# A change to a kernel

A Trainium2 kernel in raw Bass. Each change is traced through the code before it is run; then its result is given, and at the end why.

## The inputs

From the reference program:

~~~python
D_MODEL = 1024
BATCH = 1
SEQ = 256
DEPTH = 1
MIX = D_MODEL // 2
GM_CHUNK = 128
GM_GROUPS = 4
GM_GW = MIX // GM_GROUPS
CONV_WIDTH = 4
LRU_BLOCKS = 8
LRU_BW = MIX // LRU_BLOCKS
LRU_C = 8.0
N_HEADS = 8
HEAD_DIM = MIX // N_HEADS
N_KV = 2
HPG = N_HEADS // N_KV
CMP_LEN = 32
CMP_STRIDE = 16
SLC_LEN = 64
SLC_TOPN = 8
WIN = 512
Q_BLOCK = 128
NSA_Q = N_HEADS * HEAD_DIM
NSA_KV = N_KV * HEAD_DIM
POOL_WINDOWS = (2, 4, 8, 16)
POOL_GROUPS = len(POOL_WINDOWS)
POOL_GW = MIX // POOL_GROUPS
N_BRANCH = 4
N_GROUPS = 4
EXPERTS_PER_GROUP = 4
N_EXPERTS = N_GROUPS * EXPERTS_PER_GROUP
EXPERT_TOPK = 2
D_EXPERT = D_MODEL // 2
EPS = 1e-6
NEG_INF = -1e30
FORCE_SCORE = 1e6
IN_SPLITS = (MIX, MIX, MIX, MIX, NSA_Q, 6 * NSA_KV, 3 * N_HEADS, MIX, N_BRANCH * D_MODEL)
N_IN = sum(IN_SPLITS)
_gather_bg = jax.vmap(jax.vmap(_gather_blocks))
DEPTH_2 = 2
CHUNK = 64
HEAD_DIM_2 = 64
NORM_EPS = 1e-6
D_RWKV = D_MODEL // 2
N_RWKV_HEADS = D_RWKV // HEAD_DIM_2
D_CONV = D_MODEL // 2
def setup_inputs(seed=0):
    out = dict(first_inputs(seed))
    for name, value in second_inputs(seed + 1).items():
        if name != "x":
            out[name + "_2"] = value
    return out
def setup_inputs(seed=0):
    import zlib
    import numpy as np
    out = dict(_drawn_inputs(seed))
    spreads = {}
    factors = {'gm_norm_g': 8.0,
     'gm_b': 2.703,
     'lru_ba': 8.0,
     'lru_bx': 8.0,
     'cmp_pe': 8.0,
     'pool_scale': 2.914,
     'router_b_expert': 4.842,
     'a_lnx_g_2': 4.844,
     'a_lnx_b_2': 3.607,
     'b_ln_g_2': 3.477,
     'b_ln_b_2': 3.665,
     'c_q_norm_g_2': 7.591,
     'c_k_norm_g_2': 8.0,
     'router_b_group': 8.0}
    for name, (base, spread) in spreads.items():
        noise = np.random.default_rng([zlib.crc32(name.encode()), seed]).standard_normal(out[name].shape)
        drawn = base * np.exp(spread * noise) if base else spread * noise
        out[name] = jnp.asarray(drawn.astype(out[name].dtype))
    for name, factor in factors.items():
        out[name] = (out[name] * factor).astype(out[name].dtype)
    return out
~~~

## The kernel

This version passes the check below. Parts that the changes do not touch are left out, as marked.

~~~python
import numpy as np
import concourse.bass as bass
from concourse import mybir
from contextlib import ExitStack
FP32 = mybir.dt.float32
BF16 = mybir.dt.bfloat16
F32R = mybir.dt.float32r
ACT = mybir.ActivationFunctionType
ALU = mybir.AluOpType
AX = mybir.AxisListType
P = 128
D = 1024
T = 256
KD = D // P
# ... lines 15 to 17 left out
UNIT = 2048
UC = UNIT // KD
SPLIT = 3
RING = 5
# ... lines 22 to 26 left out
N_CMP = 15
# ... lines 28 to 38 left out
ARENA = 26368
SIDES_2 = ["gu", "kk", "kn", "bo"] + ["f"] + [f"hs{n}" for n in range(8)]
SCALE = HD ** -0.5
N_GRP = 4
GRP_STEPS = N_EXP // N_GRP * D_EXP // UC
MOE_STEPS = N_GRP * GRP_STEPS
N_TILES = N_GRP + 1
# ... lines 46 to 51 stand in the diff
        table[name] = (at, width)
        at += width
# ... lines 54 to 72 left out
def constants():
# ... lines 74 to 91 left out
    first = (i[:, None] // 2 == i[None, :] // 2) & (i[:, None] < i[None, :])
# ... lines 93 to 106 left out
BRANCH = 8
SQUARE = 4
BR_ORDER = (0, 3, 2, 1)
FILL = [unit for n in BR_ORDER[:2] for unit in [("mg", 4 * n + j) for j in range(4)] + [("br", 2 * n), ("br", 2 * n + 1)]] + \
    [("mg", 4 * n + j) for n in (1, 2) for j in range(4)] + [("br", 2 * n + half) for n in BR_ORDER[2:] for half in range(2)]
ITEMS = [unit + (part,) for unit in FILL for part in range(2)]
# ... lines 113 to 115 left out
MG_ITEMS = [i for i, (kind, n, part) in enumerate(ITEMS) if kind == "mg" or n // 2 in SPLIT_BR]
# ... lines 117 to 128 left out
def gated_units(gate, up, down):
    g = gate.reshape(2, 4, P, -1, UC)
    u = up.reshape(2, 4, P, -1, UC)
    both = np.stack([g, u], 4).transpose(3, 0, 2, 1, 4, 5).reshape(-1, 2, P, UNIT)
# ... lines 133 to 137 left out
def step_units(gate, up, down):
    g = gate.reshape(2, 4, P, -1, UC)
    u = up.reshape(2, 4, P, -1, UC)
    both = np.stack([g, u], 4).transpose(3, 0, 2, 1, 4, 5).reshape(-1, 2, P, UNIT)
# ... lines 142 to 144 left out
def pack(parts, given):
    out = np.zeros((P, sum(w for _, w in parts)), np.float32)
    table, _ = offsets(parts)
# ... lines 148 to 158 left out
def lay_out(a):
    a = {k: np.asarray(v) for k, v in a.items()}
    w_in = a["w_in"][0]
    first = np.concatenate([w_in[:, :3328], w_in[:, 3352:]], 1)
# ... lines 163 to 216 left out
def build(nc, x, gains, stream, small_1, cmp_w1, small_2, consts, slots, out):
    extra = 3 * (SPARSE_STEPS - MOE_STEPS)
    n_units = stream.shape[0] + extra
    with ExitStack() as ctx:
# ... lines 221 to 223 left out
        def S(name):
            if name not in sems:
                sems[name] = ctx.enter_context(nc.semaphore("s_" + name))
            return sems[name]
        with nc.sbuf_tensor("ring_lo", [P, RING, UNIT], F32R) as ring_lo:
            pass
        ring = sb("ring", [P, RING, UNIT])
        con = sb("con", [P, W_C])
        with nc.sbuf_tensor("late_1", [P, DEAD_1], F32R) as late_1:
            pass
        sm1 = sb("sm1", [P, W_1])
        sm2 = sb("sm2", [P, W_2])
        X = sb("X", [P, TT, D])
        with nc.sbuf_tensor("cmp_area", [P, 2 * 32 * HD], FP32) as cmp_area:
# ... lines 238 to 249 stand in the diff
        tiny = sb("tiny", [P, 256])
        overflow = sb("overflow", [P, 1], mybir.dt.int32)
        with nc.sbuf_tensor("arena", [P, ARENA], FP32) as arena:
            pass
        with nc.sbuf_tensor("arena_r", [P, ARENA], F32R) as arena_r:
            pass
        w_a = sb("w_a", [P, SPLIT, 2, UNIT], F32R)
        with nc.sbuf_tensor("xg", [P, 2, 2, KD, P], F32R) as xg:
            pass
        with nc.sbuf_tensor("h_route", [P, KD, T], FP32) as h_route:
# ... lines 260 to 262 left out
        with nc.sbuf_tensor("hid_m", [P, 2, 2, 2, P], F32R) as hid_m, nc.sbuf_tensor("place_m", [P, N_GRP, T], F32R) as place_m:
            pass
        hid_2 = sb("hid_2", [P, 2, 2, 2, T], F32R)
        with nc.sbuf_tensor("y_2", [P, 2, D], F32R) as y_2:
            pass
        F = sb("F", [P, TT, D])
        with nc.sbuf_tensor("junk", [P, TT, 2 * D], BF16) as junk:
            pass
        with nc.sbuf_tensor("ST", [P, TT, N_SLOT], F32R) as ST, nc.sbuf_tensor("sil_m", [P, UC], FP32) as sil_m, \
                nc.sbuf_tensor("mid_m", [P, 2, UC], FP32) as mid_m:
            pass
        sil = sb("sil", [P, TT, UC])
        hid = sb("hid", [P, 2, TT, UC])
        spare = sb("spare", [P, D // 2])
        h_hi, h_lo = h_2[:, 0, :, :], h_2[:, 1, :, :]
        bank = [ctx.enter_context(nc.psum_tensor(f"bank{n}", [P, 512], FP32)) for n in range(8)]
# ... lines 279 to 288 left out
        def tiles(ap, n):
            return ap.rearrange("p (m t) -> p m t", m=n)
# ... lines 291 to 344 left out
        g_max, k_max, rank, slot, g_ofs, m1, m2, w1, w2, g_sum = (cut(2) for _ in range(10))
        g_exp, key, one_g, in_g, o1, o2, rest, tmp_8 = (tiles(cut(8), 2) for _ in range(8))
        before = cut(4)
# ... lines 348 to 405 left out
        ss_p, ss_n, rp, rn, ss_t = small(200, 4), small(204, 2), small(206, 2), small(208, 2), small(210, 2)
# ... lines 407 to 412 left out
        FULL, unit = {}, 0
# ... lines 414 to 431 left out
        D_UNITS = {"proj": 0, "w_out": PROJ_1 + BRANCH, "moe": PROJ_1 + BRANCH + SQUARE}
# ... lines 433 to 441 left out
        STEPS = {"moe": SPARSE_STEPS, "ffn0": FFN_STEPS, "ffn1": FFN_STEPS, "ffn2": FFN_STEPS, "ffn3": FFN_STEPS}
        GU0, SPLIT0, SLOT, PREV = {}, {}, {}, {}
# ... lines 444 to 469 left out
        LO = {}
# ... lines 471 to 475 left out
        RELEASE = dict(LO)
# ... lines 477 to 483 left out
        for unit in (FULL["vs"][1] - 1, FULL["vw"][1] - 1):
# ... lines 485 to 488 left out
        def w_slot(unit):
            s = SLOT[unit]
            return w_a[:, s, :, :] if s < SPLIT else w_b[:, s - SPLIT, :, :]
        def place_A(name, s):
            return 3 * s - 1 if s else 0
# ... lines 494 to 522 left out
        def ab_at(part):
            return len(MG_ITEMS) + len(OUT_HI) + len(AB_SPLIT) + AB_PARTS.index(part) + 1
        ab_hi, ab_lo = (tiles(arena_r[:, n * KD * T:(n + 1) * KD * T], KD) for n in range(2))
        def ab_split(n):
            i, unit = AB_SPLIT.index(n), FULL[f"ab{n}"][1] - 1
            at = (2 * KD * T, phase, phase + 5 * MT * T)[i]
            return unit, arena_r[:, at:at + UNIT], len(MG_ITEMS) + len(OUT_HI) + i + 1
# ... lines 530 to 535 stand in the diff
                return name, n
            return (FOLLOW[name], n - 3 * STEPS[name]) if name in FOLLOW else None
        TURN0, HI0, H32, n_turn, n_hi, n_32 = {}, {}, {}, 0, 0, 0
        for name in ("proj", "moe", "ffn0", "ab", "ffn1", "ffn2", "c", "ffn3"):
# ... lines 540 to 545 left out
        SUMS = {"moe": ("w_out", "add"), "ffn0": ("moe", "first"), "ab": ("ffn0", "half"), "ffn1": ("ab_out", "whole"),
                "ffn2": ("ffn1", "half"), "c": ("ffn2", "half"), "ffn3": ("c_out", "whole"), "end": ("ffn3", "half")}
        SIDE_BEFORE = {"moe": "wx1"}
        def turn_bank(name, t, half):
            return 4 + 2 * t + half if name == "moe" else 2 * t + half
        FIRST_SPLIT = {"moe": "moe", "ffn1": "ffn1", "ffn3": "ffn3"}
# ... lines 552 to 558 stand in the diff
            return half_sums(name, t) is not None or (SUMS[name][1] == "whole" and t == 1)
        def scaled_rows(name, t, half):
# ... lines 561 to 563 left out
        GAIN_POST = {name: len(NORMS) - 1 + n for n, name in enumerate(["ffn0"] + POSTS)}
        def sums_ready(name, t):
            of = SUMS[name][0]
            if name == "ffn0":
                return "scattered", last_scattered(t, 1)
# ... lines 569 to 574 stand in the diff
            wide = UNIT // k // 2
            src, low = (r[:, unit % RING, :].rearrange("p (k n) -> p k n", k=k)[:, :, part * wide:(part + 1) * wide] for r in (ring, ring_lo))
# ... lines 577 to 598 left out
        for steps in (("one_g", "rt_1", "rank_read", "rt_2", "w_6", "over_ok", "rc_ok"), ("gain_row", "lg_0", "lg_1", "ranked", "rc_full", "placed"),
                      ("rt_e", "rt_e", "place_ok"), ("lam_abs", "lam_u", "log_a", "e_ok"), ("w_half", "lam_z", "lam_l"),
                      ("f_abs", "f_one", "f_ratio"), ("f_exp", "f_log"), ("ln_conv", "ln_centered", "ln_scaled"), ("ln_mean", "ln_sq", "ln_root"),
                      ("biases", "shift_6", "gate_in", "shift_3")):
# ... lines 603 to 606 left out
        def _(sp):
            group = []
            def unit_at(u):
# ... lines 610 to 615 left out
                if not group:
                    sp.wait_ge(S("route_dve"), AT["over_ok"])
# ... lines 618 to 620 left out
            def load(u):
                if u >= RING:
                    name, count = RELEASE.get(u - RING, ("unit_used", u - RING + 1))
                    sp.wait_ge(S(name), count)
                sp.dma_start(ring[:, u % RING, :], unit_at(u)).then_inc(S(f"unit{u % RING}"), 16)
            def load_gain(row, place):
                sp.dma_start(G[:, place, :], gains[row:row + 1, :].to_broadcast([P, D])).then_inc(S(f"gain{place}"), 16)
            sp.dma_start(X[:, 0, :], x[0:P, :]).then_inc(S("x"), 16)
            sp.dma_start(X[:, 1, :], x[P:T, :]).then_inc(S("x2"), 16)
            for u in range(2):
                load(u)
            sp.dma_start(sm1[:, :], small_1[:, :]).then_inc(S("sm1"), 16)
            load(2)
            sp.dma_start(con[:, P:W_C], consts[:, P:W_C]).then_inc(S("con"), 16)
# ... lines 635 to 641 stand in the diff
                if u == D_UNITS["w_out"] + SQUARE - 1:
                    sp.wait_ge(S("y_b"), 1)
                    load_gain(NB["moe"], 1)
                if u in gain_at:
# ... lines 646 to 651 stand in the diff
                    if name != "moe":
                        sp.wait_ge(S("x_new"), 4 * (NB[name] - 1))
                        load_gain(GAIN_POST[name], 0)
                load(u)
                if u == D_UNITS["moe"]:
                    sp.dma_start(slot_no, slots[:, :]).then_inc(S("slot_no"), 16)
            for t in range(TT):
                for half in range(2):
                    d = slice(512 * half, 512 * half + 512)
                    sp.wait_ge(S("x_new"), new_rows("end", t, half))
                    sp.dma_start(out[t * P:(t + 1) * P, d], X[:, t, d]).then_inc(S("stored"), 16)
            sp.wait_ge(S("stored"), 64)
        @block.gpsimd
        def _(pool):
# ... lines 666 to 677 left out
            def post_power(name):
                kind = SUMS[name][1]
                for t in range(TT):
                    if kind in ("half", "whole"):
                        pool.wait_ge(S("ss_p"), 4 * POSTS.index(name) + 2 * t + 2)
# ... lines 683 to 691 left out
            def pre_power(name, t):
                pool.wait_ge(S("ss_n"), 2 * NB[name] + t + 1)
                if name in ("moe", "ab", "c"):
                    two_sums(rn[:, t:t + 1], ss_h, t, EPS).then_inc(S("rn"), 1)
                elif name == "ffn0":
                    link(power(rn[:, t:t + 1], ss_n[:, t:t + 1], EPS))
                    pool.tensor_tensor(rn[:, t:t + 1], rn[:, t:t + 1], rp[:, t:t + 1], ALU.mult).then_inc(S("rn"), 1)
                else:
                    power(rn[:, t:t + 1], ss_n[:, t:t + 1], EPS).then_inc(S("rn"), 1)
# ... lines 701 to 716 left out
            src, dst = win_a, win_b
            for m, w in enumerate(WINDOWS):
# ... lines 719 to 721 left out
                first = C("pool_n").rearrange("p (m t) -> p m t", m=4)[:, m, :]
# ... lines 723 to 727 left out
                src, dst = dst, src
# ... lines 729 to 740 left out
        def _(act):
# ... lines 742 to 746 left out
            def evac(name, dst, func, scale=1.0, wide=None):
# ... lines 748 to 755 left out
                else:
                    src = tiles(bank[5 + n % 2][:, 0:dst.shape[1] * wide], dst.shape[1])[:, :, 0:dst.shape[2]]
                act.activation(dst, src, func, scale=scale).then_inc(S("proj_free"), 1)
            def root_mean(name, scale=1.0 / D, eps=0, width=T):
                act.wait_ge(S("side_full"), SI[name] + 1)
                act.activation(rstd[:, 0:width], bank[7][:, 0:width], ACT.Sqrt, bias=C("eps")[:, eps:eps + 1], scale=scale)\
                   .then_inc(S("side_free"), 1)
# ... lines 763 to 768 stand in the diff
            def split_ahead(name, n, units):
                if n + 2 < units:
                    split(name, n + 2)
            def post_square(name, t, half):
                kind, at = SUMS[name][1], 4 * POSTS.index(name)
                if half == 0 and half_sums(name, t):
                    act.wait_ge(S("half_sums"), half_sums(name, t))
                elif half == 0 and by_half(name, t):
                    act.wait_ge(S("unit_used"), D_UNITS[SUMS[name][0]] + (3 if name == "ffn1" else 2))
# ... lines 778 to 781 left out
                act.activation(junk[:, t, 512 * half:512 * half + 512], sums[2 * t + half][:, :], ACT.Square,
                               scale=1.0 / 16 if kind == "half" else 1.0 / 32,
# ... lines 784 to 787 left out
            def post_moe():
                def route_half(t, half):
                    act.wait_ge(S("x_turned"), 4 * NB["moe"] + 2 * t + half + 1)
                    act.activation(h_route[:, 4 * half:4 * half + 4, t * P:(t + 1) * P], tiles(bank[turn_bank("moe", t, half)][:, :], 4),
                                   ACT.Copy).then_inc(S(("x_route", "x_route_2")[half]), 1)
# ... lines 793 to 799 left out
                high_half(0, 1).then_inc(S("f_hi"), 1)
# ... lines 801 to 806 left out
                high_half(1, 1).then_inc(S("f_hi"), 1)
# ... lines 808 to 836 left out
            def ab_high(n):
                unit, high, _ = ab_split(n)
# ... lines 839 to 905 left out
            def gate_split(m):
                unit, src, dst, _ = gate_half(m)
# ... lines 908 to 953 left out
            def exp(n):
# ... lines 955 to 958 left out
                for t in range(TT):
                    if slot_of(n)[1] == 0:
                        dst, src = p_cmp[:, b, t * P:t * P + N_CMP], att_s[:, b, t * 16:t * 16 + N_CMP]
                    else:
                        a, z = (0, P) if t == 0 else (P, 3 * P)
                        dst, src = att_p[n % 3][:, a:z], att_s[:, b, a:z]
# ... lines 965 to 972 left out
            def run_item(i):
                kind, n, part = ITEMS[i]
                if i in SIDE_AT:
                    name = SIDE_AT[i]
                    act.wait_ge(S("side_full"), SI[name] + 1)
                    for t in range(2):
# ... lines 979 to 981 left out
                        else:
                            dst, bias = (th_r, hb_a) if name[:2] == "wa" else (th_i, hb_x)
# ... lines 984 to 1021 left out
            def merged_high(part):
                n = int(part[1])
                if part[0] == "u":
                    unit, high = merged_unit(n)
                    act.wait_ge(S(f"unit{unit % RING}"), 16 * (unit // RING + 1))
                    act.activation(high, ring[:, unit % RING, :], ACT.Copy).then_inc(S("gate_hi"), 1)
# ... lines 1028 to 1034 left out
            def sparse():
                m0, places = D_UNITS["moe"], 3 * SPARSE_STEPS
                def split_at(n):
                    split(*(("moe", n) if n < places else ("ffn0", n - places)))
# ... lines 1039 to 1044 left out
                def y_high(i):
                    for half in range(2):
# ... lines 1047 to 1050 left out
                        act.activation(y_2[:, 0, 512 * half:512 * half + 512], bank[6 + half][:, :], ACT.Copy).then_inc(S("y_hi"), 1)
# ... lines 1052 to 1062 left out
                for s in range(SPARSE_STEPS):
                    i, j = s // GRP_STEPS, s % GRP_STEPS
                    if s == 0:
                        act.wait_ge(S("route_dve"), AT["rc_ok"])
                    act.wait_ge(S("unit_used"), m0 + place_A("moe", s) + 2)
# ... lines 1068 to 1075 stand in the diff
                        act.activation(place_m[:, 2:4, :], tiles(bank[1][:, :], 2), ACT.Copy)
                        act.activation(place_of(N_GRP), bank[2][:, 0:T], ACT.Copy).then_inc(S("route_act"), 1)
# ... lines 1078 to 1087 left out
            def gated(name):
                last = STEPS[name] - 1
                def split_at(n):
                    at = in_order(name, n)
                    if at is not None:
                        split(*at)
                def silu(s, t):
# ... lines 1095 to 1104 stand in the diff
                    act.activation(hid_2[:, s % 2, :, 0, tok], tiles(bank[6][:, :], 2)[:, :, tok], ACT.Copy).then_inc(S("hid_hi"), 1)
                silu(0, 0)
                split(name, 3)
                split_at(4)
# ... lines 1109 to 1116 stand in the diff
                    split_at(3 * s + 5)
                silu(last, 0)
                hid_in(last - 1, range(0, 2))
                split_at(3 * last + 3)
                silu(last, 1)
                hid_in(last, range(0, 1))
# ... lines 1123 to 1130 left out
            def shifted_in(n):
                act.wait_ge(S(FULL[f"ab{n}"][0]), FULL[f"ab{n}"][1])
                for m in range(2 * n, 2 * n + 2):
                    act.activation(pp[:, m, :], bank[5 + GI[f"ab{n}"] % 2][:, (m % 2) * T:(m % 2 + 1) * T], ACT.Copy,
                                   scale=one_mu[:, m:m + 1])
# ... lines 1136 to 1143 left out
            act.activation(pp[:, 13, :], pp[:, 13, :], ACT.Tanh, scale=0.5).then_inc(S("lora_in"), 1)
            shifted_in(2)
            act.wait_ge(S("lora_full"), 1)
            for m in range(MT):
                act.activation(lw[:, m, :], bank[m // 2][:, (m % 2) * T:(m % 2 + 1) * T], ACT.Tanh,
                               bias=hd_base[:, m:m + 1], scale=0.5).then_inc(S("lora_out"), 1)
            for m in range(MT):
                act.activation(rate[:, m, :], bank[2 + m // 2][:, (m % 2) * T:(m % 2 + 1) * T], ACT.Tanh,
                               bias=hi_base[:, m:m + 1], scale=0.5).then_inc(S("lora_out"), 1)
# ... lines 1153 to 1155 left out
            act.activation(e_n[:, :, :], cum_l[:, :, :], ACT.Exp, scale=-1.0).then_inc(S("exps"), 1)
# ... lines 1157 to 1213 left out
            def roots(c):
                act.wait_ge(S("gn_var"), c + 1)
                act.activation(gn_rs[:, 8 * c:8 * c + 8], gn_sum[:, 8 * c:8 * c + 8], ACT.Sqrt, bias=C("eps")[:, 1:2],
                               scale=1.0 / HD).then_inc(S("gn_root"), 1)
# ... lines 1218 to 1239 left out
            for m in range(MT):
                act.activation(H[:, MT + m, :], cacc[:, m, :], ACT.Silu, bias=P2("ln_b")[:, m:m + 1],
                               scale=P2("ln_g")[:, m:m + 1]).then_inc(S("y_conv"), 1)
# ... lines 1243 to 1339 left out
        def _(dve):
# ... lines 1341 to 1400 left out
                    dve.tensor_tensor(h_lo[:, ks, tok], src, h_hi[:, ks, tok].bitcast(FP32), ALU.subtract).then_inc(S("h_lo"), 1)
# ... lines 1402 to 1607 left out
                    dve.tensor_tensor(y_lo[place], (u, yd)[place], y_hi[place].bitcast(FP32), ALU.subtract).then_inc(S("f_lo"), 1)
# ... lines 1609 to 1632 left out
                dve.tensor_copy(h_route[:, 4:8, 0:P], tiles(bank[turn_bank("moe", 0, 1)][:, :], 4)).then_inc(S("x_route_2"), 1)
# ... lines 1634 to 1637 left out
                dve.tensor_tensor(f_lo[:, t, :], F[:, t, :], f_hi[:, t, :].bitcast(FP32), ALU.subtract).then_inc(S("f_lo"), 1)
# ... lines 1639 to 1712 left out
                dve.tensor_tensor(ab_lo[:, :, tok], H[:, :, tok], ab_hi[:, :, tok].bitcast(FP32), ALU.subtract).then_inc(S("h_lo"), 1)
# ... lines 1714 to 1741 left out
            def sparse():
                m0, places = D_UNITS["moe"], 3 * SPARSE_STEPS
                def split_at(n):
                    split(*(("moe", n) if n < places else ("ffn0", n - places)))
# ... lines 1746 to 1770 left out
                dve.tensor_tensor(g_exp, gl, bc(g_max, 4), ALU.subtract).then_inc(S("route_dve"), 1)
# ... lines 1772 to 1799 left out
                dve.tensor_tensor(w2, m2, m1, ALU.subtract).then_inc(S("route_dve"), 1)
# ... lines 1801 to 1813 left out
                dve.tensor_copy(w_6[:, :, 4:6], bc(rn, 2)).then_inc(S("route_dve"), 1)
# ... lines 1815 to 1821 left out
                split_at(2)
# ... lines 1823 to 1825 left out
                for s in range(SPARSE_STEPS):
                    i, j = s // GRP_STEPS, s % GRP_STEPS
# ... lines 1828 to 1837 stand in the diff
                        split_at(3 * s + 3)
                    if j == 0 and i:
# ... lines 1840 to 1849 left out
                    if s == SPARSE_STEPS - 3:
                        both_gains()
                y_low(N_TILES - 1)
            def gated(name):
                last = STEPS[name] - 1
                def split_at(n):
# ... lines 1856 to 1864 stand in the diff
                    dve.wait_ge(S("hid_hi"), n)
# ... lines 1866 to 1883 stand in the diff
                hid_made(last, 1)
                hid_left(last, range(0, 1))
                split_at(3 * last + 4)
                if name == "ffn2":
                    split("c", 0)
                hid_left(last, range(1, 2))
# ... lines 1890 to 2187 left out
                dve.tensor_tensor(fo_lo[:, p, :], f_o[:, p, :], fo_hi[:, p, :].bitcast(FP32), ALU.subtract).then_inc(S("f_lo"), 1)
# ... lines 2189 to 2217 left out
        def _(pe):
# ... lines 2219 to 2242 left out
            def lo_ready(unit):
                pe.wait_ge(S(LO[unit][0]), LO[unit][1])
# ... lines 2245 to 2446 left out
            def turn(n):
                pe.wait_ge(S("p_ok"), n + 1)
                if n >= 2:
                    pe.wait_ge(S("pt_free"), n - 1)
                ps = bank[2 + n % 2]
                src = p_cmp[:, n % 2, :] if slot_of(n)[1] == 0 else att_p[n % 3]
                for b in range(2 if slot_of(n)[1] == 0 else 3):
                    ins = pe.transpose(ps[:, b * P:(b + 1) * P], src[:, b * P:(b + 1) * P], C("ident"))
                ins.then_inc(S("pt_full"), 1)
            def values(n):
                pair, kind = n // 6, slot_of(n)[1]
# ... lines 2458 to 2531 left out
            def sparse():
# ... lines 2533 to 2541 left out
                def gather(i, n):
                    at = 2 * P * (i // 2) if i < N_GRP else N_SLOT - 2 * P
                    for k in range(2):
                        d = slice((2 * n + k) * P, (2 * n + k + 1) * P)
                        for t in range(TT):
                            if i == 0 and n == 0 and k == 0:
                                pe.wait_ge(S("slots_ok"), t + 1)
                                pe.wait_ge(S("f_lo"), len(SPLIT_BR) + t + 1)
# ... lines 2550 to 2575 left out
                def down(s, fs=range(2)):
# ... lines 2577 to 2583 left out
                    for n, (f, half) in enumerate(places):
# ... lines 2585 to 2589 left out
                        if s == SPARSE_STEPS - 1 and n == 1:
                            ins.then_inc(S("gathered"), 1)
# ... lines 2592 to 2603 stand in the diff
                        pe.wait_ge(S("route_act"), AT["place_ok"])
                    if i:
                        pe.wait_ge(S("x_part"), 4 * i)
                        pe.wait_ge(S("gat_lo"), tile_ready(i + 1))
                    for t in range(TT):
                        for half in range(2):
                            for a in range(2):
                                ins = pe.matmul(sums[2 * t + half][:, :], place_of(i)[:, t * P:(t + 1) * P],
                                                y_2[:, a, 512 * half:512 * half + 512], start=(a == 0), stop=(a == 1))
# ... lines 2613 to 2615 left out
                    gather(0, n)
                pe.wait_ge(S("gat_lo"), 2)
# ... lines 2618 to 2624 stand in the diff
                    if s == 0:
                        pe.wait_ge(S("gat_lo"), 4)
# ... lines 2627 to 2667 left out
            def gated(name, then):
                u0, g0, last = D_UNITS[name], GU0[name], STEPS[name] - 1
                turns = [TURN0[name]]
                def first_gate_up(t):
                    w = [parts(u0 + j, 4) for j in range(2)]
                    for j in range(2):
                        if t == 0:
                            lo_ready(u0 + j)
                        pe.wait_ge(S("h_hi"), HI0[name] + 2 * t + j + 1)
# ... lines 2677 to 2680 left out
                    for j in range(2):
                        if t == 0 and j == 1:
                            x_turn(name, 1, (0,))
                        pe.wait_ge(S("h_lo"), HI0[name] + 2 * t + j + 1)
# ... lines 2685 to 2689 left out
                    if t == 0:
                        ins.then_inc(S("gu_0"), 1)
                        x_turn(name, 1, (1,))
                def gate_up(s, t):
                    pe.wait_ge(S("hid_ok"), 2 * (g0 + s - 1) + t + 1)
                    a = place_A(name, s)
                    for j in range(2):
# ... lines 2697 to 2699 left out
                        for k in range(4):
                            x_hi, x_lo = (x[:, 4 * j + k, t * P:(t + 1) * P] for x in (h_hi, h_lo))
                            first, end = j == 0 and k == 0, j == 1 and k == 3
# ... lines 2703 to 2707 left out
                    if t == 0:
                        ins.then_inc(S("gu_0"), 1)
                def turn(s, ts):
                    pe.wait_ge(S("hid_ok"), 2 * (g0 + s) + ts.stop)
                    if turns[0]:
                        pe.wait_ge(S("hid_done"), turns[0])
                    turns[0] += 1
                    for t in ts:
                        for f in range(2):
                            ins = pe.transpose(bank[6][:, f * T + t * P:f * T + (t + 1) * P], hid[:, s % 2, t, f * P:(f + 1) * P],
                                               C("ident"))
                    ins.then_inc(S("hid_turned"), 1)
# ... lines 2720 to 2726 left out
                def down_ready(s, ts):
                    pe.wait_ge(S("hid_done"), TURN0[name] + s + ts.start + 1)
                    lo_ready(u0 + place_D(name, s))
                def down_tile(s, t):
                    for f in range(2):
                        for half in range(2):
                            ins = down(s, t, f, half)
                    return ins
                def down_last(t, between=False):
                    for half in range(2):
# ... lines 2737 to 2740 left out
                        if half == 0:
                            ins.then_inc(S("half_sums"), 1)
# ... lines 2743 to 2751 stand in the diff
                    if s < last:
                        down_ready(s - 1, range(0, 2))
                        down_tile(s - 1, 0)
                        down_tile(s - 1, 1).then_inc(S("unit_used"), 1)
                down_ready(last - 1, range(0, 2))
# ... lines 2757 to 2761 left out
                down_tile(last - 1, 1).then_inc(S("unit_used"), 1)
                down_ready(last, range(1, 2))
                down_last(1, then == "ffn2").then_inc(S("unit_used"), 1)
# ... lines 2765 to 2768 left out
            def ab_unit(n):
# ... lines 2770 to 2775 left out
                pe.wait_ge(S("h_lo"), HI0["ab"] + 2)
# ... lines 2777 to 2795 left out
                ab_unit_tile(n, 1, n == AB_ORDER[0]).then_inc(S("unit_used"), 1)
# ... lines 2797 to 3210 left out
~~~

## The check

Each version is built for the chip and then run in the instruction-level simulator with its race detector on. The run must end, and the outputs must be finite and agree with the reference within bounds. A version can fail by a data race, a semaphore race, a deadlock, NaN or inf, wrong values, a read of memory that it has not written, or a refusal by the build. The simulator fills memory that was never written with NaN and refuses most reads of bytes that still belong to an earlier tile.

## Change 1, to the kernel above

~~~diff
--- before.py
+++ after.py
@@ -46,6 +46,7 @@
 SPARSE_STEPS = N_TILES * GRP_STEPS
 N_SLOT = N_TILES * P
 FFN_STEPS = D_FF // UC
+PAIRS = (3, 7)
 def offsets(parts):
     at, table = 0, {}
     for name, width in parts:
@@ -238,12 +239,16 @@
             pass
         with nc.sbuf_tensor("xg_third", [P, 2, KD, P], F32R) as xg_third:
             pass
+        with nc.sbuf_tensor("sum_hi", [P, UNIT], F32R) as sum_hi:
+            pass
         G = sb("G", [P, 2, D])
         gain_row, ones_row = G[0:1, 0, :], G[0:1, 1, 0:P]
         with nc.sbuf_tensor("f_hi", [P, TT, D], F32R) as f_hi:
             pass
         H = sb("H", [P, KD, T])
         with nc.sbuf_tensor("f_lo", [P, TT, D], F32R) as f_lo:
+            pass
+        with nc.sbuf_tensor("xs_hi", [P, 4, 4, P], F32R) as xs_hi:
             pass
         SQ = sb("SQ", [P, KD, T])
         rstd = sb("rstd", [P, T])
@@ -530,6 +535,21 @@
         def conv_rows(part):
             n = int(part[1])
             return slice(MT + 2 * n, MT + 2 * n + 2)
+        x_raw, x_sum = tiles(sm1[:, 0:KD * T], KD), H[:, :, :].rearrange("p k t -> p (k t)").rearrange("p (i k t) -> p i k t", i=4, k=4)
+        xs_lo = f_hi[:, :, :].rearrange("p t n -> p (t n)").rearrange("p (i k t) -> p i k t", i=4, k=4)
+        w_sum, w_sum_lo = F[:, :, :].rearrange("p t n -> p (t n)"), y_2[:, :, :].rearrange("p a n -> p (a n)")
+        m_1, c_12, c_22, c_21 = (sm1[:, 512 * n:512 * n + 512] for n in range(4))
+        FFNS = ["ffn0", "ffn1", "ffn2", "ffn3"]
+        PAIR_DVE = ["t1", "t3", "t2", "t4", "t2_lo", "u2", "t4_lo", "u3", "c21", "t1_lo", "w", "c12", "c22"]
+        FFN_DVE = ["x_raw", "s1", "s2", "s3", "s4"] + [f"{step}_0" for step in PAIR_DVE[:3]] + ["s_lo"] + [f"{step}_0" for step in PAIR_DVE[3:]] \
+            + [f"{step}_{i}" for i in range(1, len(PAIRS)) for step in PAIR_DVE]
+        FFN_ACT = ["s_hi"] + [f"{step}_{i}" for i in range(len(PAIRS)) for step in ("t2_hi", "m1", "t4_hi", "t1_hi")]
+        FFN_PE = [f"{step}_{i}" for i in range(len(PAIRS)) for step in ("m6", "m7", "m4", "m5")]
+        def ffn_at(steps, name, step):
+            return SPARSE_STEPS + FFNS.index(name) * len(steps) + steps.index(step) + 1
+        def pair_units(name, s):
+            a = D_UNITS[name] + place_A(name, s)
+            return a, a + 1, a + 3, a + 4
         FOLLOW = {"moe": "ffn0", "ffn1": "ffn2"}
         def in_order(name, n):
             if n < 3 * STEPS[name]:
@@ -552,7 +572,6 @@
         POSTS = [name for name in NORMS if name in SUMS and SUMS[name][1] in ("half", "whole")]
         SCALED = ("proj", "ab", "c")
         PRE_LAST = ("ffn2",)
-        FFNS = ["ffn0", "ffn1", "ffn2", "ffn3"]
         def half_sums(name, t):
             return 2 * FFNS.index(SUMS[name][0]) + t + 1 if SUMS[name][0] in FFNS else None
         def by_half(name, t):
@@ -569,6 +588,14 @@
             if t == 0:
                 return "sums_0", NB[name] - (NB[name] > NB["ffn0"])
             return "unit_used", D_UNITS[of] + (3 * STEPS[of] if of in STEPS else SQUARE)
+        for name in FFNS:
+            for i, s in enumerate(PAIRS):
+                b11, b21, _, _ = pair_units(name, s)
+                RELEASE[b11] = ("ffn_pe", ffn_at(FFN_PE, name, f"m6_{i}"))
+                RELEASE[b21] = ("ffn_pe", ffn_at(FFN_PE, name, f"m4_{i}"))
+        def tops_done(name, s):
+            paired = 2 * len(PAIRS) * FFNS.index(name) + 2 * sum(n + 1 < s for n in PAIRS)
+            return GU0[name] + s + 1 - paired
         def gate_half(m):
             kind, n, part = ITEMS[MG_ITEMS[m]]
             unit, k = (FULL[f"mg{n}"][1] - 1, KD) if kind == "mg" else (FULL[f"br{n}b"][1] - 1, MT)
@@ -635,7 +662,7 @@
             for u in range(3, RING):
                 load(u)
             sp.dma_start(sm2[:, :], small_2).then_inc(S("sm2"), 16)
-            gain_at = {D_UNITS[of] + (102 if of == "moe" else 7): name for name, of in (
+            gain_at = {D_UNITS[of] + (102 if of == "moe" else 3 * FFN_STEPS - 2 if of in FFNS else 7): name for name, of in (
                 ("ffn0", "moe"), ("ab", "ffn0"), ("ffn1", "ab"), ("ffn2", "ffn1"), ("c", "ffn2"),
                 ("ffn3", "c"), ("end", "ffn3"))}
             for u in range(RING, n_units):
@@ -646,6 +673,8 @@
                     name = gain_at[u]
                     if name == "ffn0":
                         sp.wait_ge(S("unit_used"), D_UNITS["moe"] + place_A("moe", 4 * GRP_STEPS - 1) + 2)
+                    if name in SUMS and SUMS[name][0] in FFNS:
+                        sp.wait_ge(S("ffn_pe"), ffn_at(FFN_PE, SUMS[name][0], FFN_PE[-1]))
                     if name != "end":
                         sp.wait_ge(S("hs"), 4 * NB[name])
                         load_gain(NB[name], 1)
@@ -763,6 +792,8 @@
             def split(name, n):
                 unit = D_UNITS[name] + n
                 act.wait_ge(S(f"unit{unit % RING}"), 16 * (unit // RING + 1))
+                if name in FFNS and (n - 2) % 3 == 0 and (n - 2) // 3 in PAIRS:
+                    act.wait_ge(S("ffn_dve"), ffn_at(FFN_DVE, name, f"t2_{PAIRS.index((n - 2) // 3)}"))
                 if PREV[unit] is not None:
                     act.wait_ge(S("unit_used"), PREV[unit] + 1)
                 act.activation(w_slot(unit)[:, 0, :], ring[:, unit % RING, :], ACT.Copy).then_inc(S("w_hi"), 1)
@@ -1068,8 +1099,8 @@
                     act.activation(sil_m[:, :], bank[4][:, 0:UC], ACT.Silu, scale=rc[:, 6 * i + 4:6 * i + 5]).then_inc(S("m_silu"), 1)
                     if s:
                         split_at(3 * s + 3)
-                    act.wait_ge(S("m_turned"), s + 1)
-                    act.activation(hid_m[:, s % 2, :, 0, :], tiles(bank[5][:, 0:T], 2), ACT.Copy).then_inc(S("m_hi"), 1)
+                    act.wait_ge(S("ffn_pe"), s + 1)
+                    act.activation(hid_m[:, s % 2, :, 0, :], tiles(bank[5][:, 0:T], 2), ACT.Copy).then_inc(S("ffn_act"), 1)
                     if s == 2:
                         act.wait_ge(S("pe_step"), AT["placed"])
                         act.activation(place_m[:, 0:2, :], tiles(bank[0][:, :], 2), ACT.Copy)
@@ -1095,10 +1126,44 @@
                     if s == 0:
                         act.wait_ge(S("rn"), 2 * NB[name] + t + 1)
                     if t == 0:
-                        act.wait_ge(S("gu_0"), GU0[name] + s + 1)
+                        act.wait_ge(S("gu_0"), tops_done(name, s))
                     else:
                         act.wait_ge(S("unit_used"), D_UNITS[name] + place_A(name, s) + 2)
-                    act.activation(sil[:, t, :], bank[4 + t][:, 0:UC], ACT.Silu, scale=rn[:, t:t + 1]).then_inc(S("silu"), 1)
+                    silu_of(bank[4 + t], t)
+                def silu_of(src, t):
+                    act.activation(sil[:, t, :], src[:, 0:UC], ACT.Silu, scale=rn[:, t:t + 1]).then_inc(S("silu"), 1)
+                def pair_ahead(i, s):
+                    if i == 0:
+                        act.wait_ge(S("ffn_dve"), ffn_at(FFN_DVE, name, "s4"))
+                        act.activation(xs_hi[:, :, :, :], x_sum, ACT.Copy).then_inc(S("ffn_act"), 1)
+                    else:
+                        act.wait_ge(S("ffn_pe"), ffn_at(FFN_PE, name, f"m5_{i - 1}"))
+                    act.wait_ge(S("ffn_dve"), ffn_at(FFN_DVE, name, f"t2_{i}"))
+                    act.activation(sum_hi[:, :], ring[:, pair_units(name, s)[0] % RING, :], ACT.Copy).then_inc(S("ffn_act"), 1)
+                def pair(i, s):
+                    b11, b21, _, _ = pair_units(name, s)
+                    act.wait_ge(S("unit_used"), b11 + 1)
+                    act.activation(m_1, bank[4][:, :], ACT.Copy).then_inc(S("ffn_act"), 1)
+                    hid_in(s - 1, range(0, 2))
+                    split_at(3 * s + 3)
+                    act.wait_ge(S("ffn_dve"), ffn_at(FFN_DVE, name, f"t4_{i}"))
+                    act.wait_ge(S("ffn_pe"), ffn_at(FFN_PE, name, f"m6_{i}"))
+                    act.activation(sum_hi[:, :], ring[:, b21 % RING, :], ACT.Copy).then_inc(S("ffn_act"), 1)
+                    act.wait_ge(S("unit_used"), b21 + 1)
+                    silu_of(bank[4], 0)
+                    split_at(3 * s + 4)
+                    act.wait_ge(S("ffn_pe"), ffn_at(FFN_PE, name, f"m4_{i}"))
+                    act.activation(sum_hi[:, :], w_sum, ACT.Copy).then_inc(S("ffn_act"), 1)
+                    act.wait_ge(S("ffn_dve"), ffn_at(FFN_DVE, name, f"c21_{i}"))
+                    silu_of(c_21, 1)
+                    split_at(3 * s + 5)
+                    hid_in(s, range(0, 2))
+                    split_at(3 * s + 6)
+                    for t, c in enumerate((c_12, c_22)):
+                        act.wait_ge(S("ffn_dve"), ffn_at(FFN_DVE, name, f"c{t + 1}2_{i}"))
+                        silu_of(c, t)
+                    split_at(3 * s + 7)
+                    split_at(3 * s + 8)
                 def hid_in(s, ts):
                     act.wait_ge(S("hid_turned"), TURN0[name] + s + ts.start + 1)
                     tok = slice(P * ts.start, P * ts.stop)
@@ -1109,8 +1174,14 @@
                 silu(0, 1)
                 split_at(5)
                 for s in range(1, last):
+                    if s in PAIRS:
+                        pair(PAIRS.index(s), s)
+                    if s in PAIRS or s - 1 in PAIRS:
+                        continue
                     silu(s, 0)
                     hid_in(s - 1, range(0, 2))
+                    if s + 1 in PAIRS:
+                        pair_ahead(PAIRS.index(s + 1), s + 1)
                     split_at(3 * s + 3)
                     silu(s, 1)
                     split_at(3 * s + 4)
@@ -1828,10 +1899,10 @@
                     dve.wait_ge(S("m_silu"), s + 1)
                     e = 6 * i + j // 2
                     dve.scalar_tensor_tensor(mid_m[:, s % 2, :], bank[4][:, UC:2 * UC], rc[:, e:e + 1], sil_m[:, :], ALU.mult, ALU.mult)\
-                       .then_inc(S("m_ok"), 1)
+                       .then_inc(S("ffn_dve"), 1)
                     if s < SPARSE_STEPS - 1:
                         split_at(3 * s + 3)
-                    dve.wait_ge(S("m_hi"), s + 1)
+                    dve.wait_ge(S("ffn_act"), s + 1)
                     dve.tensor_tensor(hid_m[:, s % 2, :, 1, :], tiles(bank[5][:, 0:T], 2), hid_m[:, s % 2, :, 0, :].bitcast(FP32),
                                       ALU.subtract).then_inc(S("m_lo"), 1)
                     if s == SPARSE_STEPS - 1:
@@ -1856,9 +1927,9 @@
                     at = in_order(name, n)
                     if at is not None:
                         split(*at)
-                def hid_made(s, t):
+                def hid_made(s, t, src=None):
                     dve.wait_ge(S("silu"), 2 * (GU0[name] + s) + t + 1)
-                    dve.scalar_tensor_tensor(hid[:, s % 2, t, :], bank[4 + t][:, UC:2 * UC], rn[:, t:t + 1], sil[:, t, :], ALU.mult, ALU.mult)\
+                    dve.scalar_tensor_tensor(hid[:, s % 2, t, :], (bank[4 + t] if src is None else src)[:, UC:2 * UC], rn[:, t:t + 1], sil[:, t, :], ALU.mult, ALU.mult)\
                        .then_inc(S("hid_ok"), 1)
                 def hid_left(s, ts):
                     n = TURN0[name] + s + ts.start + 1
@@ -1866,18 +1937,101 @@
                     tok = slice(P * ts.start, P * ts.stop)
                     dve.tensor_tensor(hid_2[:, s % 2, :, 1, tok], tiles(bank[6][:, :], 2)[:, :, tok],
                                       hid_2[:, s % 2, :, 0, tok].bitcast(FP32), ALU.subtract).then_inc(S("hid_done"), 1)
+                def own(step):
+                    dve.wait_ge(S("ffn_dve"), ffn_at(FFN_DVE, name, step))
+                def x_sums():
+                    dve.tensor_tensor(x_raw, h_hi[:, :, :].bitcast(FP32), h_lo[:, :, :].bitcast(FP32), ALU.add).then_inc(S("ffn_dve"), 1)
+                    own("x_raw")
+                    a11, a12, a21 = x_raw[:, 0:4, 0:P], x_raw[:, 4:8, 0:P], x_raw[:, 0:4, P:T]
+                    a22 = x_raw[:, 4:8, P:T]
+                    dve.tensor_tensor(x_sum[:, 0], a21, a22, ALU.add).then_inc(S("ffn_dve"), 1)
+                    own("s1")
+                    dve.tensor_tensor(x_sum[:, 1], x_sum[:, 0], a11, ALU.subtract).then_inc(S("ffn_dve"), 1)
+                    dve.tensor_tensor(x_sum[:, 2], a11, a21, ALU.subtract).then_inc(S("ffn_dve"), 1)
+                    own("s2")
+                    dve.tensor_tensor(x_sum[:, 3], a12, x_sum[:, 1], ALU.subtract).then_inc(S("ffn_dve"), 1)
+                def weight_sums(i, s):
+                    b11, b21, b12, b22 = pair_units(name, s)
+                    raw = [ring[:, b % RING, :] for b in (b11, b21, b12, b22)]
+                    if i:
+                        dve.wait_ge(S("ffn_pe"), ffn_at(FFN_PE, name, f"m5_{i - 1}"))
+                    dve.wait_ge(S(f"unit{b12 % RING}"), 16 * (b12 // RING + 1))
+                    dve.tensor_tensor(w_sum, raw[2], raw[0], ALU.subtract).then_inc(S("ffn_dve"), 1)
+                    dve.wait_ge(S(f"unit{b22 % RING}"), 16 * (b22 // RING + 1))
+                    dve.tensor_tensor(raw[2], raw[3], raw[2], ALU.subtract).then_inc(S("ffn_dve"), 1)
+                    own(f"t3_{i}")
+                    dve.tensor_tensor(raw[0], raw[2], raw[0], ALU.add).then_inc(S("ffn_dve"), 1)
+                def last_weight_sum(i, s):
+                    b11, b21, _, _ = pair_units(name, s)
+                    own(f"t2_{i}")
+                    dve.tensor_tensor(ring[:, b21 % RING, :], ring[:, b21 % RING, :], ring[:, b11 % RING, :], ALU.subtract)\
+                       .then_inc(S("ffn_dve"), 1)
+                def sum_left(step, dst, src):
+                    dve.wait_ge(S("ffn_act"), ffn_at(FFN_ACT, name, step))
+                    dve.tensor_tensor(dst, src, sum_hi[:, :].bitcast(FP32), ALU.subtract).then_inc(S("ffn_dve"), 1)
+                def ring_left(step, unit):
+                    sum_left(step, ring_lo[:, unit % RING, :], ring[:, unit % RING, :])
+                def x_left():
+                    dve.wait_ge(S("ffn_act"), ffn_at(FFN_ACT, name, "s_hi"))
+                    dve.tensor_tensor(xs_lo, x_sum, xs_hi[:, :, :, :].bitcast(FP32), ALU.subtract).then_inc(S("ffn_dve"), 1)
+                def joined(dst, ps, more):
+                    dve.tensor_tensor(dst, ps[:, :], more, ALU.add).then_inc(S("ffn_dve"), 1)
+                def pair(i, s):
+                    b11, b21, _, b22 = pair_units(name, s)
+                    hid_left(s - 1, range(0, 2))
+                    dve.wait_ge(S("ffn_act"), ffn_at(FFN_ACT, name, f"m1_{i}"))
+                    dve.wait_ge(S("ffn_pe"), ffn_at(FFN_PE, name, f"m6_{i}"))
+                    joined(c_12, bank[7], m_1)
+                    split_at(3 * s + 3)
+                    hid_made(s, 0)
+                    ring_left(f"t4_hi_{i}", b21)
+                    dve.wait_ge(S("ffn_pe"), ffn_at(FFN_PE, name, f"m7_{i}"))
+                    joined(c_22, bank[7], m_1)
+                    split_at(3 * s + 4)
+                    dve.wait_ge(S("ffn_pe"), ffn_at(FFN_PE, name, f"m4_{i}"))
+                    joined(c_21, bank[7], m_1)
+                    sum_left(f"t1_hi_{i}", w_sum_lo, w_sum)
+                    hid_made(s, 1, c_21)
+                    dve.wait_ge(S("unit_used"), b22 + 1)
+                    own(f"u2_{i}")
+                    joined(c_12, bank[4], c_12)
+                    hid_left(s, range(0, 2))
+                    split_at(3 * s + 5)
+                    dve.wait_ge(S("ffn_pe"), ffn_at(FFN_PE, name, f"m5_{i}"))
+                    own(f"w_{i}")
+                    joined(c_12, bank[5], c_12)
+                    joined(c_22, bank[5], c_22)
+                    hid_made(s + 1, 0, c_12)
+                    split_at(3 * s + 6)
+                    hid_made(s + 1, 1, c_22)
+                    split_at(3 * s + 7)
+                    split_at(3 * s + 8)
                 hid_made(0, 0)
                 split(name, 3)
                 split_at(4)
                 hid_made(0, 1)
                 split_at(5)
                 for s in range(1, last):
+                    if s in PAIRS:
+                        pair(PAIRS.index(s), s)
+                    if s in PAIRS or s - 1 in PAIRS:
+                        continue
                     hid_made(s, 0)
                     hid_left(s - 1, range(0, 2))
+                    if s + 1 == PAIRS[0]:
+                        x_left()
                     split_at(3 * s + 3)
+                    if s + 1 in PAIRS:
+                        last_weight_sum(PAIRS.index(s + 1), s + 1)
                     hid_made(s, 1)
+                    if s + 1 in PAIRS:
+                        ring_left(f"t2_hi_{PAIRS.index(s + 1)}", pair_units(name, s + 1)[0])
                     split_at(3 * s + 4)
                     split_at(3 * s + 5)
+                    if s + 2 in PAIRS:
+                        if s + 2 == PAIRS[0]:
+                            x_sums()
+                        weight_sums(PAIRS.index(s + 2), s + 2)
                 hid_made(last, 0)
                 hid_left(last - 1, range(0, 2))
                 split_at(3 * last + 3)
@@ -2592,12 +2746,12 @@
                     if fs.stop == 2:
                         ins.then_inc(S("unit_used"), 1)
                 def turn(s):
-                    pe.wait_ge(S("m_ok"), s + 1)
+                    pe.wait_ge(S("ffn_dve"), s + 1)
                     if s:
                         pe.wait_ge(S("m_lo"), s)
                     for f in range(2):
                         ins = pe.transpose(bank[5][:, f * P:(f + 1) * P], mid_m[:, s % 2, f * P:(f + 1) * P], C("ident"))
-                    ins.then_inc(S("m_turned"), 1)
+                    ins.then_inc(S("ffn_pe"), 1)
                 def scatter(i):
                     pe.wait_ge(S("y_lo"), 2 * i + 2)
                     if i == 0:
@@ -2618,7 +2772,7 @@
                 for s in range(SPARSE_STEPS):
                     i, j = s // GRP_STEPS, s % GRP_STEPS
                     if s:
-                        pe.wait_ge(S("m_ok"), s)
+                        pe.wait_ge(S("ffn_dve"), s)
                     if j == 0 and i:
                         pe.wait_ge(S("gat_lo"), tile_ready(i))
                     gate_up(s, 0)
@@ -2743,9 +2897,53 @@
                             if between:
                                 x_turn(then, 0, (0,))
                     return ins
+                def sum_ready(step):
+                    pe.wait_ge(S("ffn_dve"), ffn_at(FFN_DVE, name, step))
+                def product(b, x, w, first):
+                    w = [of.rearrange("p (k n) -> p k n", k=4) for of in w]
+                    for k in range(4):
+                        pe.matmul(bank[b][:, :], x[0][:, k, :], w[0][:, k, :], start=(first and k == 0), stop=False, skip_group_check=not first)
+                        pe.matmul(bank[b][:, :], x[0][:, k, :], w[1][:, k, :], start=False, stop=False, skip_group_check=not first)
+                        ins = pe.matmul(bank[b][:, :], x[1][:, k, :], w[0][:, k, :], start=False, stop=(k == 3), skip_group_check=not first)
+                    return ins
+                def pair(i, s):
+                    b11, b21, b12, b22 = pair_units(name, s)
+                    own = [[x[:, 4 * j:4 * j + 4, t * P:(t + 1) * P] for x in (h_hi, h_lo)] for t, j in ((0, 0), (0, 1), (1, 1))]
+                    both = [[x[:, n, :, :] for x in (xs_hi, xs_lo)] for n in range(4)]
+                    whole = [[w_slot(b)[:, a, :] for a in range(2)] for b in (b11, b21, b12, b22)]
+                    pe.wait_ge(S("hid_ok"), 2 * (g0 + s - 1) + 1)
+                    lo_ready(b11)
+                    product(4, own[0], whole[0], True).then_inc(S("unit_used"), 1)
+                    turn(s - 1, range(0, 2))
+                    sum_ready(f"t2_lo_{i}")
+                    product(7, both[1], (sum_hi[:, :], ring_lo[:, b11 % RING, :]), True).then_inc(S("ffn_pe"), 1)
+                    pe.wait_ge(S("ffn_act"), ffn_at(FFN_ACT, name, f"m1_{i}"))
+                    lo_ready(b21)
+                    product(4, own[1], whole[1], False).then_inc(S("unit_used"), 1)
+                    sum_ready(f"u2_{i}")
+                    lo_ready(b12)
+                    product(7, both[2], whole[2], False).then_inc(S("ffn_pe"), 1)
+                    down_ready(s - 1, range(0, 2))
+                    down_tile(s - 1, 0)
+                    sum_ready(f"u3_{i}")
+                    product(7, own[2], (sum_hi[:, :], ring_lo[:, b21 % RING, :]), False).then_inc(S("ffn_pe"), 1)
+                    down_tile(s - 1, 1).then_inc(S("unit_used"), 2)
+                    pe.wait_ge(S("hid_ok"), 2 * (g0 + s) + 1)
+                    lo_ready(b22)
+                    product(4, both[3], whole[3], True).then_inc(S("unit_used"), 1)
+                    turn(s, range(0, 2))
+                    sum_ready(f"t1_lo_{i}")
+                    product(5, both[0], (sum_hi[:, :], w_sum_lo), True).then_inc(S("ffn_pe"), 1)
+                    down_ready(s, range(0, 2))
+                    down_tile(s, 0)
+                    down_tile(s, 1).then_inc(S("unit_used"), 1)
                 first_gate_up(0)
                 first_gate_up(1)
                 for s in range(1, last + 1):
+                    if s in PAIRS:
+                        pair(PAIRS.index(s), s)
+                    if s in PAIRS or s - 1 in PAIRS:
+                        continue
                     gate_up(s, 0)
                     turn(s - 1, range(0, 2))
                     gate_up(s, 1)
~~~

### Trace

1. Hunks in order.
- `PAIRS = (3, 7)`: steps 3,4 and 7,8 of each FFN are joined.
- `sum_hi` is opened and closed just before `G`; `xs_hi` is opened and closed just before `SQ`.
- New views: `x_raw`, `m_1`, `c_12`, `c_22`, `c_21` on sm1; `x_sum` on H; `xs_lo` on f_hi; `w_sum` on F; `w_sum_lo` on y_2. Step lists and `ffn_at` are added.
- `FFNS` moves up. RELEASE of b11 and b21 changes; `tops_done` is new.
- `gain_at` moves to unit 3*FFN_STEPS-2 after an FFN, with an `ffn_pe` wait.
- ACT: the split of b12 waits for t2; `pair_ahead` and `pair` are added.
- MoE's `m_ok`, `m_hi`, `m_turned` become `ffn_dve`, `ffn_act`, `ffn_pe`.
- DVE: sums, remainders, joins. PE: seven products on banks 4, 5, 7.

2. Is the algebra right? With A rows as token halves and B columns as steps s and s+1, DVE forms S1=A21+A22, S2=S1-A11, S3=A11-A21, S4=A12-S2. It forms T1=B12-B11 in F, T3=B22-B12 in b12's ring slot, T2=T3+B11 in b11's slot, and B21-T2 in b21's slot. Bank 4 holds A11·B11, copied to m_1, then gains A12·B21: C11. Bank 7 holds S2·T2, then +S3·T3, then +A22·(B21-T2). Adding m_1 at those points gives U2, U3 and C21. Then c_12 gains S4·B22 and S1·T1, and c_22 = U3 + S1·T1. These are the four correct blocks. `hid_made(s, 1, c_21)` and `hid_made(s + 1, 0, c_12)` match the rows and steps.

3. Are the units right? `place_A` is 3s-1, so s=3 gives b11=8, b21=9, b12=11, b22=12, with D_2=10. These are five consecutive units in RING=5, all distinct slots. When DVE takes t1 at the end of s=1 it has split 6, 7, 8. Loads of 11 and 12 need units 6 and 7 released. The lines filling LO are left out; `RELEASE = dict(LO)` and `lo_ready` show a split unit being released at its low part. On that reading both loads proceed.

4. Is a raw unit overwritten too early? t2 writes slot 8 after split(8) at s=1. t4 writes slot 9 at s=2 after `split_at(9)`. t3 writes slot 11 before its split, which is intended: `whole[2]` must be T3. ACT's split of 11 waits for t2, as (11-2)%3=0 and (11-2)//3=3. T3 precedes t2, so it is complete.

5. Do the counters follow issue order? DVE s=1: x_raw, s1 to s4, t1, t3, t2. s=2: s_lo, t4, t2_lo. s=3: u2, t4_lo, u3, c21, t1_lo, w, c12, c22. This is FFN_DVE exactly. For 7: t1, t3, t2 at s=5; t4, t2_lo at s=6; the rest at 7. ACT gives s_hi, t2_hi, m1, t4_hi, t1_hi; PE gives m6, m7, m4, m5. The base SPARSE_STEPS is one MoE increment per step on each semaphore, so `ffn_at` values are exact.

6. unit_used over the pair: +1 (8), +1 (9), +2 at down D_2 (10 and 11), +1 (12), +1 for D_3 (13). The total is six for units 8 to 13. `b22 + 1` = 13 is reached exactly after S4·B22. Unit 11 is counted late but read earlier, which is conservative. gu_0 loses two increments per pair; at s=5 `4 < 5` subtracts 2, at s=9 it subtracts 4, and each earlier FFN subtracts 4. This agrees.

7. sum_hi over three uses. T2 high is written in `pair_ahead`; DVE t2_lo reads it; m6 follows t2_lo. t4_hi waits for m6. m4 waits for u3, which DVE issues after t4_lo. t1_hi waits for m4. m5 waits for t1_lo. The next pair's first write waits for m5_0. Each overwrite follows both readers.

8. sum_hi is 2048 fp32, the same 8 KiB as G. Could a gain be destroyed? The next gains load at 3F-2 after `FFN_PE[-1]`, m5 of the second pair. Could that stall the units m5 needs? A step after 8 must exist, as the DVE loop ends before `last`; 3F-2 is at least 28, and nothing before m5_1 needs beyond 26. The current FFN's gains were consumed before s4, for which `pair_ahead` waits, while `pair_ahead` runs after step 2. This closes as far as printed.

9. In-place remainders: xs_lo is f_hi's bytes, 8 KiB over H, with the same (i k t) layout as x_sum. w_sum_lo is y_2 over F, and ring_lo is over ring. Every subtraction writes the element it reads. The xs_hi read waits for s_hi. All operands of the products come from F32R tensors written by ACT or DVE, all on partition 0.

10. Dependent DVE reads: the Trainium skill's VectorE page warns that the drain does not make same-engine read-after-write safe. x_raw→s1, s1→s2, s2→s4, t3→t2, t2→t4, u2→w and w→c12 each have an `own` wait. hid_made's reads of c_* follow the silu that waited for them. c_22's second join follows `own(w)`, later than u3. t1 reads raw[2] before t3 overwrites it in place, with no `own` wait between the two.

11. Banks. Bank 4 start waits for hid_ok of (s-1, 0); the second product waits for m1; S4·B22 waits for hid_made(s,0). Bank 7 writes wait for u2 and u3, and the next pair's t2_lo comes after c21. Bank 5 follows turn(s-1), which waits for hid_made(s-1,1). gate_up(5,0) and (5,1) wait for hid_made(4,·), issued after both bank joins. No two engines hold a bank at once. `start` is set only for first products, and the PSUM page's adding where bits are set gives the sums.

12. Deadlock at s=3? Load 13 waits for m6, whose inputs are present. ACT takes m1, hid_in(2), split 12, then t4_hi. DVE takes hid_left(2), u2, split 12, hid_made(3,0), t4_lo, u3, split 13. Load 14 waits for m4, which needs u3 only; ACT's split 14 comes after c21. PE turn(3) waits for hid_made(3,1), which needs silu of c_21. ACT hid_in(3) then lets DVE hid_left(3), and m5 needs only t1_lo, earlier. D_3=13 is already split. Splits 15 to 17 load into slots 10, 11, 12, already released. No cycle appears.

13. Reuse of hid, hid_2 and sil: hid_made(4) overwrites hid slot 0 after hid_left(2). hid_in(3) writes hid_2 slot 1 after down(1). silu of c_12 follows hid_made(3,0) through c12. These hold. x_raw overlaps m_1, but ACT waited for s4 before any m_1 write.

14. Unseen: W_1, later uses of sm1, H, SQ and F across the FFNs, and any left-out wait on the old m_ names. `DEAD_1` and `late_1` suggest sm1 is dead late. No printed line contradicts these uses.

15. Weighing: the riskiest access is ACT's rewriting of sum_hi beneath PE and DVE readers, closed by the waits on m6, m4 and m5. Extra rounding from the block sums stays small, since both split parts are kept. The forecast is a pass, with the remaining doubt on unseen buffer lifetimes.

Verdict before the run: it passes the check (chance of passing: 76 in 100).

### Result

The version passed the check. It also gave the right result on a Trainium2 chip.

## Why change 1 passed

A near version read memory that it had not written, or went out of bounds:

~~~text
RuntimeError: Attempt to read data for sbuf tensor xs_hi (id: 20) accessed memory that's potentially conflicting with
  - f_lo (line 249, 
~~~

From that version to this one:

~~~diff
--- before.py
+++ after.py
@@ -537,5 +537,5 @@
             return slice(MT + 2 * n, MT + 2 * n + 2)
         x_raw, x_sum = tiles(sm1[:, 0:KD * T], KD), H[:, :, :].rearrange("p k t -> p (k t)").rearrange("p (i k t) -> p i k t", i=4, k=4)
-        xs_lo = f_lo[:, :, :].rearrange("p t n -> p (t n)").rearrange("p (i k t) -> p i k t", i=4, k=4)
+        xs_lo = f_hi[:, :, :].rearrange("p t n -> p (t n)").rearrange("p (i k t) -> p i k t", i=4, k=4)
         w_sum, w_sum_lo = F[:, :, :].rearrange("p t n -> p (t n)"), y_2[:, :, :].rearrange("p a n -> p (a n)")
         m_1, c_12, c_22, c_21 = (sm1[:, 512 * n:512 * n + 512] for n in range(4))
@@ -2903,7 +2903,7 @@
                     w = [of.rearrange("p (k n) -> p k n", k=4) for of in w]
                     for k in range(4):
-                        pe.matmul(bank[b][:, :], x[0][:, k, :], w[0][:, k, :], start=(first and k == 0), stop=False)
-                        pe.matmul(bank[b][:, :], x[0][:, k, :], w[1][:, k, :], start=False, stop=False)
-                        ins = pe.matmul(bank[b][:, :], x[1][:, k, :], w[0][:, k, :], start=False, stop=(k == 3))
+                        pe.matmul(bank[b][:, :], x[0][:, k, :], w[0][:, k, :], start=(first and k == 0), stop=False, skip_group_check=not first)
+                        pe.matmul(bank[b][:, :], x[0][:, k, :], w[1][:, k, :], start=False, stop=False, skip_group_check=not first)
+                        ins = pe.matmul(bank[b][:, :], x[1][:, k, :], w[0][:, k, :], start=False, stop=(k == 3), skip_group_check=not first)
                     return ins
                 def pair(i, s):
~~~

The easy place to break was the home of `xs_lo`. `f_lo` and `xs_hi` are each opened and closed just before `SQ`, so both name the same bytes: 2 × 1024 and 4 × 4 × 128 are each 2048 fp32 per partition, 8 KiB.

The near version put `xs_lo` on `f_lo`. `x_left` then wrote the low parts over the high parts of the input sums. The message names a read of `xs_hi` that conflicts with `f_lo`. It does not print the reading instruction; likely it is the first product using `both[1]`.

`xs_lo = f_hi[:, :, :]...` moves the low parts onto `H`, which holds `x_sum`. `x_left` waits for `s_hi`, so ACT has copied the sums out, and each subtraction replaces the element that it reads. No printed line of the same FFN reads `x_sum` afterwards. `xs_hi` stays whole for both pairs, since `x_left` no longer writes its bytes and `s_hi` is written once per FFN. The diff also adds `skip_group_check=not first` to `product`; the message says nothing of that.

The deciding rule comes from the check and the message: most reads of bytes last written under another name are refused. On a chip the near version would likely have multiplied low parts as high ones (not run). The passing version was right on the chip, as the result states separately.

The trace in hindsight. The forecast was right. Step 9 decided it by putting `xs_lo` over `H` and requiring `s_hi` first. It missed the other half: `xs_hi` shares bytes with `f_lo`, so step 15's riskiest access, `sum_hi`, was not where the near version broke.

Step 8 is false in "`pair_ahead` runs after step 2": it is called inside pass `s = 2`, after `silu(2, 0)` and `hid_in(1, ...)`, before `split_at(9)`.

Steps 3 and 14 rested on left-out lines for the releases and on a guess from `DEAD_1`. The pass settles those doubts for this run: lifetimes of `sm1`, `H`, `SQ` and `F`.

To carry over. When a change adds a tensor by opening and closing it before another, list every name that shares those bytes. Check that two parts needed together, such as a high part and its remainder, do not land on the same ones.
